# A change to a kernel

A Trainium2 kernel in raw Bass. Each change is traced through the code before it is run; then its result is given, and at the end why.

## The inputs

From the reference program:

~~~python
D_MODEL = 1024
BATCH = 1
SEQ = 128
DEPTH = 2
DEC_BATCH = 1
DEC_SEQ = 512
PAST_LEN = 128
GRID_W = 64
HEAD_DIM = 64
A_HEADS = 6
A_KV = 2
A_GRP = A_HEADS // A_KV
C_HEADS = 6
C_KV = 2
C_GRP = C_HEADS // C_KV
B_GROUPS = 4
B_GROUP_CH = 64
B_WIDTH = B_GROUPS * B_GROUP_CH
A_Q = A_HEADS * HEAD_DIM
A_KVW = A_KV * HEAD_DIM
C_Q = C_HEADS * HEAD_DIM
C_KVW = C_KV * HEAD_DIM
N_BRANCH = 3
WINDOW = 128
BLOCK = 128
CHUNK = 128
N_EXPERTS = 16
EXPERT_FF = 1024
CAP_FACTOR = 2
ROPE_THETA = 10000.0
ROPE_FREQS = HEAD_DIM // 4
EPS = 1e-6
SPLIT_SIZES = (A_Q, A_KVW, A_KVW, B_WIDTH, B_WIDTH, C_Q, C_KVW, C_KVW, N_BRANCH * D_MODEL)
SPLIT_IDX = tuple(int(i) for i in np.cumsum(SPLIT_SIZES)[:-1])
IN_WIDTH = sum(SPLIT_SIZES)
kernel_name = 'hybrid_diffusion_prefix_step'
_drawn_inputs = setup_inputs
def setup_inputs(seed: int = 0) -> dict:
    key = jax.random.key(seed)
    ks = iter(jax.random.split(key, 40))
    def nrm(shape, scale=1.0):
        return jax.random.normal(next(ks), shape, jnp.float32) * scale
    def gain(shape):
        return 1.0 + nrm(shape, 0.02)
    D, E, F = D_MODEL, N_EXPERTS, EXPERT_FF
    return {
        'x_prompt': nrm((BATCH, SEQ, D)),
        'x_sample': nrm((DEC_BATCH, DEC_SEQ, D)),
        'cache_a_k': nrm((DEC_BATCH, DEPTH, PAST_LEN, A_KV, HEAD_DIM)),
        'cache_a_v': nrm((DEC_BATCH, DEPTH, PAST_LEN, A_KV, HEAD_DIM)),
        'cache_c_k': nrm((DEC_BATCH, DEPTH, PAST_LEN, C_KV, HEAD_DIM)),
        'cache_c_v': nrm((DEC_BATCH, DEPTH, PAST_LEN, C_KV, HEAD_DIM)),
        'c': nrm((DEC_BATCH, D)),
        'c_ctx': nrm((D,)),
        'norm1_g': gain((DEPTH, D)),
        'w_mod': nrm((DEPTH, D, 6 * D), 0.5 * D ** -0.5),
        'b_mod': nrm((DEPTH, 6 * D), 0.01),
        'w_in': nrm((DEPTH, D, IN_WIDTH), D ** -0.5),
        'a_q_norm': gain((DEPTH, HEAD_DIM)),
        'a_k_norm': gain((DEPTH, HEAD_DIM)),
        'a_sink': nrm((DEPTH, A_HEADS), 0.5),
        'b_v_norm': gain((DEPTH, B_WIDTH)),
        'b_ws': nrm((DEPTH, B_GROUPS, CHUNK, CHUNK), CHUNK ** -0.5),
        'b_bs': gain((DEPTH, B_GROUPS, CHUNK)),
        'c_q_norm': gain((DEPTH, HEAD_DIM)),
        'c_k_norm': gain((DEPTH, HEAD_DIM)),
        'w_a_o': nrm((DEPTH, A_Q, D), A_Q ** -0.5),
        'w_b_o': nrm((DEPTH, B_WIDTH, D), B_WIDTH ** -0.5),
        'w_c_o': nrm((DEPTH, C_Q, D), C_Q ** -0.5),
        'w_out': nrm((DEPTH, D, D), D ** -0.5),
        'norm2_g': gain((DEPTH, D)),
        'w_router': nrm((DEPTH, D, E), D ** -0.5),
        'b_router': nrm((DEPTH, E), 0.01),
        'w_gate': nrm((DEPTH, E, D, F), D ** -0.5),
        'w_up': nrm((DEPTH, E, D, F), D ** -0.5),
        'w_down': nrm((DEPTH, E, F, D), F ** -0.5),
    }
def setup_inputs(seed=0):
    import zlib
    import numpy as np
    out = dict(_drawn_inputs(seed))
    spreads = {}
    factors = {'cache_a_k': 5.161,
     'cache_a_v': 4.39,
     'cache_c_k': 7.808,
     'cache_c_v': 7.114,
     'norm1_g': 2.931,
     'b_mod': 3.751,
     'a_q_norm': 8.0,
     'a_k_norm': 2.729,
     'a_sink': 8.0,
     'b_v_norm': 8.0,
     'b_bs': 8.0,
     'c_q_norm': 8.0,
     'c_k_norm': 2.906,
     'norm2_g': 6.106,
     'b_router': 8.0}
    for name, (base, spread) in spreads.items():
        noise = np.random.default_rng([zlib.crc32(name.encode()), seed]).standard_normal(out[name].shape)
        drawn = base * np.exp(spread * noise) if base else spread * noise
        out[name] = jnp.asarray(drawn.astype(out[name].dtype))
    for name, factor in factors.items():
        out[name] = (out[name] * factor).astype(out[name].dtype)
    return out
~~~

## The kernel

This version passes the check below. Parts that the changes do not touch are left out, as marked.

~~~python
from contextlib import ExitStack
import concourse.bass as bass
from concourse import mybir
D = 1024
KB = D // 128
NS = 4
NT = NS + 1
N = 128 * NT
DEPTH = 2
HD = 64
E = 16
CS, CP = 64, 16
CT = CS + CP
UB = 4
UNITS_E = 12 * E
AHEAD = 3
ERING = 5
FFC = 6
EPS = 1e-6
SCALE = HD ** -0.5
PARTS = [("gate", 0), ("up", 0)] + [p for e in range(E - 1) for p in (("gate", e + 1), ("down", e), ("up", e + 1))] + \
    [("down", E - 1)]
PART_NO = {p: i for i, p in enumerate(PARTS)}
TURNS_E = [("x", 0)] + [t for p in PARTS for t in ({"gate": [("x", 1)] if p[1] == 0 else [("h", p[1] - 1)],
                                                   "down": [("x", p[1] + 2)] if p[1] + 2 < E else [],
                                                   "up": []}[p[0]])] + [("h", E - 1)]
TURN_E = {t: i for i, t in enumerate(TURNS_E)}
TE = len(TURNS_E)
TURN_AT = {PART_NO[("gate", 0)]: ("x", 1)}
TURN_AT |= {PART_NO[("gate", e + 1)]: ("h", e) for e in range(E - 1)}
TURN_AT |= {PART_NO[("down", e)]: ("x", e + 2) for e in range(E - 2)}
QU, GV, WO = 7, 12, 4
WU = QU + GV + WO
NK = (2, 3, 3)
MC, MR = 8, 16
MODS = MC + MR
UNITS = 16
def unit(u):
    p, kv = divmod(u, 2)
    bi, item = divmod(p, 4)
    return 1 - bi, kv, item, 3 if item == 3 else 4, [4] if item == 3 else [0, 1, 2, 3, 5]
def span(u, b):
    br, kv, item, nt, blocks = unit(u)
    if item == 3 or br == 1 or b == 5:
        return 0, nt
    return max(b - 1, 0), min(b + 2, NS)
def score_steps(u):
    br, kv, item, nt, blocks = unit(u)
    return 1 if item == 3 else (5 if br else 4)
def weave(main, fill):
    out, k = [], 0
    for i, m in enumerate(main):
        out.append(m)
        while k < len(fill) and (k + 1) * len(main) <= (i + 1) * len(fill):
            out += fill[k]
            k += 1
    return out + [t for f in fill[k:] for t in f]
def attention(units):
    def first(u):
        return [("qt", u)] + [("s", u, i) for i in range(score_steps(u))]
    def second(u):
        blocks = unit(u)[4]
        out = []
        for i in range(len(blocks) + 1):
            if i < len(blocks):
                out.append(("st", u, blocks[i]))
            if i:
                out.append(("pv", u, blocks[i - 1]))
        return out
    out, late = first(units[0]) + [("mt", units[0])], []
    for i, u in enumerate(units):
        more = i + 1 < len(units)
        nxt = first(units[i + 1]) if more else []
        own = second(u)
        k = max(len(own) - 3, 1)
        out += weave(own[:k], [[t] for t in late + nxt]) + own[k:-1]
        if more:
            out.append(("mt", units[i + 1]))
        out += [own[-1], ("nm", u)]
        late = [("nt", u // 2)] if u % 2 else []
    return out + late
def steps(l):
    mods = [(l, j) for j in range(MC, MODS)] + ([(l + 1, j) for j in range(MC)] if l + 1 < DEPTH else [])
    pending = []
    def mod():
        if pending:
            return [("ms", *pending.pop())]
        if mods:
            pending.append(mods.pop(0))
            return [("mp", *pending[0])]
        return []
    def part(wu, *parts):
        return [("w", wu, i) for i in parts] if wu < WU else []
    s = []
    if l:
        s += part(0, 0, 1, 2, 3) + part(1, 0, 1, 2, 3)
    s += [("x", 0), ("x", 1), ("x", 2)]
    if l == 0:
        s += [("cond",), ("sq", 0), ("sq", 1)]
        for j in range(MC):
            s.append(("mp", l, j))
            if j:
                s.append(("ms", l, j - 1))
        s += [("ms", l, MC - 1)] + part(0, 0, 1, 2, 3)
    else:
        for i in range(8):
            s += mod()
        s += [("sq", 0), ("sq", 1)]
    s.append(("ht", 0))
    for t in range(NT):
        if t + 3 < NT:
            s.append(("x", t + 3))
        if t + 2 < NT:
            s.append(("sq", t + 2))
        if t + 1 < NT:
            s.append(("ht", t + 1))
        s.append(("q", 0, t))
        if l == 0 and t:
            s += part(1, t - 1)
    s.append(("tab",))
    for t in range(NT):
# ... lines 122 to 168 left out
    def gates(v0, v1, extra=()):
        extra, out = list(extra), []
        for v in range(v0, v1):
            for i in range(4):
                k = [("g", v, i // 2, i % 2)] + mod()
                if i >= 2:
                    k += part(QU + v + 1, 2 * i - 3)
                k.append(("p", v, i // 2, i % 2))
                if i in (1, 2):
                    k += part(QU + v + 1, 2 * i - 2)
                if i == 2 and v + 1 < GV:
                    k.append(("wo", v + 1))
                if extra:
                    k.append(extra.pop(0))
                out.append(k)
        return out
    f += gates(0, 4, [("na", 0, t) for t in range(NT)])
    s += weave(c, f)
    s.append(("kv", 1))
    f = gates(4, 8)
    a = attention(range(8, 16))
    for t in (("kt", 0, 0), ("kt", 0, 1), a.pop(0)):
        s.append(t)
        s += f.pop(0)
    s += weave(a, f)
    s += [("kv", 0), ("xb",), ("rf",)]
    for i, t in enumerate(t for k in gates(8, 12) for t in k):
        s.append(t)
        if i == 9:
            s.append(("rg",))
        if t[0] == "p" and t[3] == 1:
            s.append(("md", 2 * (t[1] % 4) + t[2]))
    s.append(("g1",))
    for w in range(2):
        for t in range(NT):
            s.append(("o", w, t))
            if t:
                s += part(QU + GV + w + 1, t - 1)
            if w == 0 and t:
                s += part(WU - 1, t - 1)
# ... lines 209 to 219 left out
STEPS = [steps(l) for l in range(DEPTH)]
ALL = [(l, *s) for l in range(DEPTH) for s in STEPS[l]]
def number(kinds):
    return {k: i for i, k in enumerate(k for k in ALL if k[1] in kinds)}
FG = number(("mp", "ms", "q", "g", "p", "o"))
def emptied_by_act(k):
    return k[1] in ("mp", "g") or k[1] == "q" and k[3] % 2 == 0
FA = {k: i for i, k in enumerate(k for k in FG if emptied_by_act(k))}
FD = {k: i for i, k in enumerate(k for k in FG if not emptied_by_act(k))}
FG_AT = list(FG)
TN = number(("ws", "kt", "qt", "mt", "nt", "sv", "ob"))
TN_AT = list(TN)
TA = {k: i for i, k in enumerate(k for k in TN if k[1] != "sv")}
TD = {k: i for i, k in enumerate(k for k in TN if k[1] in ("kt", "qt", "nt", "sv", "ob"))}
SN = number(("s",))
STN = number(("st",))
PVN = number(("pv",))
MO = number(("mp",))
MS_ROW = {k: i for i, k in enumerate(k for k in ALL if k[1] == "ms" and k[3] >= MC)}
GN = number(("g",))
PN = number(("p",))
MDN = number(("md",))
NSN = number(("ns",))
ON = number(("o",))
WN = number(("w",))
RN = number(("sq", "nr", "bn", "x1"))
def w_last(l, wu):
    if wu < QU:
        return FG[l, "q", wu, NT - 1]
    if wu < QU + GV:
        return FG[l, "g", wu - QU, 1, 1]
    return FG[l, "o", wu - QU - GV, NT - 1]
def w_slot(l, wu):
    return 2 if wu == WU - 1 else (l * (WU - 1) + wu) % 2
def w_before(l, wu):
    if wu == WU - 1:
        return FG[l, "p", GV - 1, 1, 1]
    if wu >= 2:
        return w_last(l, wu - 2)
    return w_last(l - 1, WU - 3 + wu) if l else None
def q_cols(u):
    return [("c", 0), ("c", 256), ("b", 256), ("b", 0), ("v", 0), ("a", 0), ("a", 256)][u]
EARLY = 5
def early(k):
    return k[0] == 0 and k[1] == "mp" and k[2] == 0 and k[3] < MC
MSLOT = [k for k in MO if not early(k)]
MSN = {k: i for i, k in enumerate(MSLOT)}
E_SLOT_N = [len(range(s, E * FFC, ERING)) for s in range(ERING)]
def w_part(k):
    return k[1] == "w" and k[3] == 0
def released(k):
    l, kind = k[:2]
    first = FG[0, "mp", 0, MC - 1 - EARLY] if l == 0 else -1
    if kind == "w":
        b = w_before(l, k[2])
        return first if b is None or l and k[2] < 2 else b
    if kind == "mp":
        if early(k):
            return FG[0, "mp", 0, k[3] - EARLY] if k[3] >= EARLY else -1
        return FG[MSLOT[MSN[k] - 1]] if MSN[k] else first
    if kind == "wo":
        return FG[l, "p", k[2] - 2, 1, 1] if k[2] >= 2 else first
    return FG[l, "q", 0, NT - 1]
LOADS = [sorted([k for k in ALL if k[0] == l and (k[1] in ("mp", "wo") or w_part(k))] + [(l, "vgain")], key=released)
         for l in range(DEPTH)]
def build(nc, A, outs, scratch):
    f32 = mybir.dt.float32
    f32r = mybir.dt.float32r
    u32 = mybir.dt.uint32
    ALU = mybir.AluOpType
    ACT = mybir.ActivationFunctionType
    AX = mybir.AxisListType
    y_prompt, y_sample, new_a_k, new_a_v, new_c_k, new_c_v = outs
    xs_d, xn_d, g_d, graw_d = scratch
    ctx = ExitStack()
    with ctx:
        def sem(name):
            return ctx.enter_context(nc.semaphore(name))
        end = [(nc.sbuf_base + 31) // 32 * 32]
        def place(name, at, shape, dt=f32):
            t = nc.alloc_sbuf_tensor_at(name, shape, dt, offset=int(at))
            return t
        def small(name, shape, dt=f32):
            n = 4
            for d in shape[1:]:
                n *= d
            at = end[0]
            end[0] += (n + 31) // 32 * 32
            return place(name, at, shape, dt)
        ident = small("ident", [128, 128])
        identr = small("identr", [128, 128], f32r)
# ... lines 311 to 341 left out
        K = 1024
# ... lines 343 to 361 left out
        WR = [place(f"WR{i}", w_at[i], [128, KB, 256]) for i in range(3)]
        WL = [place(f"WL{i}", w_at[i], [128, KB, 256], f32r) for i in range(3)]
        WH = [place(f"WH{i}", (z_hi, z_hi + 8 * K, z_yc + 8 * K)[i], [128, KB, 256], f32r) for i in range(3)]
        MW = place("MW", z_ring + 16 * K, [128, KB, 256])
        MWE = place("MWE", z_ht, [128, EARLY, KB, 256])
        WOR = place("WOR", z_wo, [128, 2, 3, 256])
        WOL = place("WOL", z_wo, [128, 2, 3, 256], f32r)
        WOH = place("WOH", z_wo + 6 * K, [128, 2, 3, 256], f32r)
        HTH = place("HTH", z_ht, [128, KB, N], f32r)
        HTL = place("HTL", z_ht + 20 * K, [128, KB, N], f32r)
        MG = place("MG", z_mg, [128, KB, N])
        YB = place("YB", z_mg, [128, NT, 512])
        TB = place("TB", z_mg + 10 * K, [128, 2, 4, NT, HD])
        SQA = place("SQA", z_mg, [128, 2, 512])
        TMA = place("TMA", z_gs + 2560, [128, 512])
        YC = place("YC", z_yc, [128, NT, 512])
        YA = place("YA", z_ya, [128, NT, 512])
        OBH = place("OBH", z_ob, [128, 2, N], f32r)
        OBL = place("OBL", z_ob + 5 * K, [128, 2, N], f32r)
        OCH = place("OCH", z_oc, [128, 3, N], f32r)
        OCL = place("OCL", z_oc + 7680, [128, 3, N], f32r)
        OAH = place("OAH", z_yc, [128, 3, N], f32r)
        OAL = place("OAL", z_yc + 7680, [128, 3, N], f32r)
        VS = place("VS", z_vs, [128, 2, NT + 1, 2, HD + 1])
# ... lines 386 to 389 left out
        P = place("P", z_p, [128, 3, 512])
        NP = place("NP", z_np, [128, NS, 128])
        MX = place("MX", z_mt, [128, 2, NS, 66], f32r)
        GS = place("GS", z_gs, [128, 2, 320])
        GT = place("GT", z_gs + 2560, [128, 320])
        XS = [place(f"XS{i}", z_oc + 4 * K * i, [128, D]) for i in range(3)]
        XN = [place(f"XN{i}", z_oc + 12 * K + 4 * K * i, [128, D]) for i in range(2)]
        HM = [place(f"HM{i}", (z_oc + 20 * K, z_qs)[i], [128, D]) for i in range(2)]
        SQC = place("SQC", z_p, [128, 2, 512])
        TMC = place("TMC", z_p + 4 * K, [128, 512])
        JUNK = place("JUNK", z_p, [128, D])
        ROPE = place("ROPE", z_ks, [128, 2, NT, HD])
        GAIN = place("GAIN", z_ks + 2560, [128, 4, HD])
        WSR = place("WSR", z_ks + 4 * K, [128, 4, 128])
        WST = place("WST", z_oc + 8 * K, [128, 4, 128])
        VGAIN = place("VGAIN", z_oc + 10 * K, [128, 256])
        SQB = place("SQB", z_oc + 3 * K, [128, NT * 256])
# ... lines 407 to 409 left out
        MTH = place("MTH", z_oc, [128, KB, N], f32r)
        MTL = place("MTL", z_oc + 20 * K, [128, KB, N], f32r)
# ... lines 412 to 415 left out
        XM = [place(f"XM{i}", z_ht + 20 * K + 4 * K * i, [128, D]) for i in range(2)]
        JUNK2 = place("JUNK2", z_ht + 28 * K, [128, D])
        G1 = place("G1", z_ht + 32 * K, [128, 2, D])
        UPD = place("UPD", z_wo, [128, 2, 256])
# ... lines 420 to 430 left out
        ER = [place(f"ER{i}", e_at[i], [128, 4, D]) for i in range(ERING)]
# ... lines 432 to 437 left out
        hh = place("hh", z_m + 23 * K, [CT, D])
        sil = place("sil", z_m + 27 * K, [CT, D])
        osc = place("osc", z_m + 31 * K, [CT, 2, D])
        g2bc = place("g2bc", z_m + 39 * K, [CT, D])
        assert z_m + 43 * K <= z_mg and z_oc + 64 * K <= z_end + 2048
        ps = ctx.enter_context(nc.psum_tensor("ps", [128, 8, 512], f32))
        w_in = [sem(f"w_in{i}") for i in range(3)]
        m_in = sem("m_in")
        early_in = [sem(f"early_in{i}") for i in range(EARLY)]
        wo_in = [sem(f"wo_in{i}") for i in range(2)]
        e_in = [sem(f"e_in{i}") for i in range(ERING)]
        x_in = [sem(f"x_in{i}") for i in range(3)]
        cond_in = sem("cond_in")
        col_in = sem("col_in")
        par_in = sem("par_in")
        PARS = 11
        const_ready = sem("const_ready")
        cond_silu = sem("cond_silu")
        cond_done = sem("cond_done")
        cond_ready = sem("cond_ready")
        fg_done = sem("fg_done")
        f_act = sem("f_act")
        f_dve = sem("f_dve")
        t_done = sem("t_done")
        t_act = sem("t_act")
        t_dve = sem("t_dve")
        row_saved = sem("row_saved")
        mod_ready = sem("mod_ready")
        sq_done = sem("sq_done")
        xn_ready = sem("xn_ready")
        hq_done = sem("hq_done")
# ... lines 469 to 528 left out
        ADDED = [0, 16 * E, 16 * E + 32 * E]
        def rows_in(l, t):
            if l:
                return xs_d[128 * t:128 * t + 128]
            return A["x_sample"][0, 128 * t:128 * t + 128] if t < NS else A["x_prompt"][0]
        def rows_out(l, t):
            if l < DEPTH - 1:
                return xs_d[128 * t:128 * t + 128]
            return y_sample[0, 128 * t:128 * t + 128] if t < NS else y_prompt[0]
        def w_filled(eng, l, wu):
            n = l + 1 if wu == WU - 1 else (l * (WU - 1) + wu) // 2 + 1
            eng.wait_ge(w_in[w_slot(l, wu)], 16 * n)
        def w_free(eng, l, wu):
            b = w_before(l, wu)
            if b is not None:
                eng.wait_ge(fg_done, b + 1)
        def raw_of(n):
            m = n // 2
            return m % ERING, m // ERING, ER[m % ERING][:, 2 * (n % 2):2 * (n % 2) + 2]
        def pair(v):
            return ("B", "C", "A")[v // 4]
        def turned_out(tok, low):
            if tok[0] == "ob":
                o, i = (OBH, OBL)[low], tok[1]
                if i < 2:
                    return o[:, i, 0:512], ps[:, 5]
                return o[:, 0:2, 512:640], ps[:, 5, 0:256].rearrange("p (g n) -> p g n", g=2)
            bi, item = divmod(tok[1], 4)
            o = ((OCH, OCL), (OAH, OAL))[bi][low]
            if item < 3:
                return o[:, item, 0:512], ps[:, 5]
            return o[:, 0:3, 512:640], ps[:, 5, 0:384].rearrange("p (g n) -> p g n", g=3)
        block = ctx.enter_context(nc.Block())
        @block.sync
        def _(sp):
            sp.dma_start(condrow[0:KB], A["c"][0].rearrange("(k p) -> k p", p=128)).then_inc(cond_in, 16)
            sp.dma_start(condrow[KB:2 * KB], A["c_ctx"].rearrange("(k p) -> k p", p=128)).then_inc(cond_in, 16)
            for l in range(DEPTH):
                def load(k):
                    if k[1] == "mp":
                        _, _, lm, j = k
                        src = A["w_mod"][lm, j].rearrange("p (k n) -> p k n", k=KB)
                        if early(k):
                            if j >= EARLY:
                                sp.wait_ge(fg_done, FG[0, "mp", 0, j - EARLY] + 1)
                            sp.dma_start(MWE[:, j % EARLY], src).then_inc(early_in[j % EARLY], 16)
                        else:
                            n = MSN[k]
                            if n:
                                sp.wait_ge(fg_done, FG[MSLOT[n - 1]] + 1)
                            sp.dma_start(MW[:, :, :], src).then_inc(m_in, 16)
                    elif k[1] == "w":
                        wu = k[2]
                        w_free(sp, l, wu)
                        if l and wu < 2:
                            sp.wait_ge(lo_ready, l * UNITS_E)
                        sp.dma_start(WR[w_slot(l, wu)][:, :, :],
                                     A["w_in_out"][l, wu].rearrange("p (k n) -> p k n", k=KB)
                                     ).then_inc(w_in[w_slot(l, wu)], 16)
                    elif k[1] == "vgain":
                        sp.wait_ge(hq_done, l * 4 * NT + 2 * NT)
                        par(VGAIN[:, :], A["b_v_norm"][l:l + 1].to_broadcast([128, 256]))
                    else:
                        v = k[2]
                        nk = NK[v // 4]
                        if v >= 2:
                            sp.wait_ge(fg_done, FG[l, "p", v - 2, 1, 1] + 1)
                        elif l:
                            sp.wait_ge(added, ADDED[l])
                        sp.dma_start(WOR[:, v % 2, 0:nk], A[f"w_o_{pair(v).lower()}"][l, v % 4].rearrange(
                            "p (k n) -> p k n", k=nk)).then_inc(wo_in[v % 2], 16)
                def par(dst, src):
                    sp.dma_start(dst, src).then_inc(par_in, 16)
                ahead = 2 if l else 0
                for k in LOADS[l][:ahead]:
                    load(k)
                if l:
                    sp.wait_ge(added, ADDED[l])
                if l == 0:
                    for k in LOADS[l][:EARLY]:
                        load(k)
                    ahead = EARLY
                    for d in range(DEPTH):
                        sp.dma_start(bcol[:, d], A["b_col"][d]).then_inc(col_in, 16)
                        sp.dma_start(ncol[:, d], A["n_col"][d]).then_inc(col_in, 16)
                par(ROPE[:, :, :, :], A["rope"])
                par(GAIN.rearrange("p a d -> p (a d)"), A["qk_gain"][l:l + 1].to_broadcast([128, 4 * HD]))
                par(WSR[:, :, :], A["b_ws"][l].rearrange("g p q -> p g q"))
                par(sink[:, :], A["a_sink"][l:l + 1].to_broadcast([128, 6]))
                par(brt[:, :], A["b_router"][l:l + 1].to_broadcast([128, E]))
                par(bs[:, :], A["b_bs"][l])
                par(ckraw[:, :, :], A["cache_k"][l])
                par(wr[:, :, :], A["w_router"][l].rearrange("(k p) n -> p k n", p=128))
                for br in range(2):
                    par(VS[:, br, NT, :, 0:HD], A["cache_v"][l, :, br].rearrange("p (v d) -> p v d", v=2))
                for k in LOADS[l][ahead:]:
                    load(k)
                for m in range(E * FFC):
                    if m == 0:
                        sp.wait_ge(fg_done, w_last(l, WU - 1) + 1)
                        sp.wait_ge(md_lo, (l + 1) * KB)
                    if m == 3:
                        sp.wait_ge(x_ready, (l + 1) * WO * NT)
                    if m == 4:
                        sp.wait_ge(xm_ready, (l + 1) * NT)
                    if m >= ERING:
                        sp.wait_ge(lo_ready, l * UNITS_E + 2 * (m - ERING) + 2)
                    p, e = PARTS[m // 2]
                    w = A[f"w_{p}"]
                    sp.dma_start(ER[m % ERING][:, :, :], w[l, e, m % 2].rearrange("p (k n) -> p k n", k=4)
                                 ).then_inc(e_in[m % ERING], 16)
        @block.gpsimd
        def _(pool):
            pool.memset(ident[:, :], 0.0).then_inc(pool_step, 1)
            pool.memset(maskf[:, :, :], 0.0).then_inc(pool_step, 1)
            pool.wait_ge(pool_step, 2)
            pool.affine_select(out=ident[:, :], in_=ident[:, :], compare_op=ALU.not_equal, fill=1.0, base=0,
                               pattern=[[-1, 128]], channel_multiplier=1).then_inc(const_ready, 1)
            pool.affine_select(out=maskf[:, 0], in_=maskf[:, 0], compare_op=ALU.is_ge, fill=-1.0e30, base=0,
                               pattern=[[1, 128]], channel_multiplier=-1).then_inc(const_ready, 1)
            pool.affine_select(out=maskf[:, 1], in_=maskf[:, 1], compare_op=ALU.is_ge, fill=-1.0e30, base=0,
                               pattern=[[-1, 128]], channel_multiplier=1).then_inc(const_ready, 1)
            for l in range(DEPTH):
                for tok in STEPS[l]:
                    kind = tok[0]
                    key = (l, *tok)
                    if kind == "ms" and tok[2] >= MC:
                        pool.wait_ge(f_dve, FD[key] + 1)
                        c = 256 * (tok[2] - MC)
                        pool.dma_start(graw_d[:, c:c + 256], rowb[:, :]).then_inc(row_saved, 16)
                    elif kind == "kv":
# ... lines 660 to 686 left out
                    elif kind == "g1":
                        pool.wait_ge(g_saved, 32 * (l + 1))
                        pool.wait_ge(fg_done, FG[l, "g", GV - 1, 1, 1] + 1)
                        for s in range(2):
                            pool.dma_start(G1[:, s], g_d[s, 0:1].to_broadcast([128, D])).then_inc(g1_in, 16)
                        pool.wait_ge(md_lo, KB * (l + 1))
                        for a in range(2):
                            for s in range(2):
                                pool.dma_start(M2[:, a, s], g_d[s, 1 + a:2 + a].to_broadcast([128, D])
                                               ).then_inc(m2_in, 16)
                    elif kind == "h2":
# ... lines 698 to 705 left out
                pool.sem_inc(moe_init, 1)
                pool.dma_start(g2bc[0:CS], g_d[0, 3:4, :].to_broadcast([CS, D])).then_inc(g2_in, 16)
                pool.dma_start(g2bc[CS:CT], g_d[1, 3:4, :].to_broadcast([CP, D])).then_inc(g2_in, 16)
                for n in range(AHEAD):
                    pool.wait_ge(hi_ready, l * UNITS_E + n + 1)
# ... lines 711 to 713 left out
                def gather(e):
                    if e >= 2:
                        pool.wait_ge(te_done, l * 2 * TE + 2 * TURN_E["x", e - 2] + 2)
                    pool.indirect_dma_start(xg[:, e % 2], None, xn_d,
                                            bass.IndirectOffsetOnAxis(ap=idxs[:, e:e + 1], axis=0)
                                            ).then_inc(xg_ready[e % 2], 16)
                def add(e):
                    pool.wait_ge(out_ready, l * E + e + 1)
                    pool.wait_ge(added, ADDED[l] + 16 * (1 + l // (DEPTH - 1)) * e)
                    o = osc[:, e % 2]
                    if l < DEPTH - 1:
                        pool.indirect_dma_start(xs_d, bass.IndirectOffsetOnAxis(ap=idxs[:, e:e + 1], axis=0), o, None,
                                                compute_op=ALU.add).then_inc(added, 16)
                    else:
                        pool.indirect_dma_start(y_sample[0], bass.IndirectOffsetOnAxis(ap=idxs[0:CS, e:e + 1], axis=0),
                                                o[0:CS], None, compute_op=ALU.add).then_inc(added, 16)
                        pool.indirect_dma_start(y_prompt[0], bass.IndirectOffsetOnAxis(ap=idxp[:, e:e + 1], axis=0),
                                                o[CS:CT], None, compute_op=ALU.add).then_inc(added, 16)
# ... lines 732 to 740 left out
        def _(pe):
# ... lines 742 to 745 left out
            def bank_of(key):
                n = FG[key]
                if n >= 2:
                    b = FG_AT[n - 2]
                    if b in FA:
                        pe.wait_ge(f_act, FA[b] + 1)
                    else:
                        pe.wait_ge(f_dve, FD[b] + 1)
                return 6 + n % 2
            def t_bank(key):
                n = TN[key]
                if n:
                    b = TN_AT[n - 1]
                    if b in TD:
                        pe.wait_ge(t_dve, TD[b] + 1)
                    else:
                        pe.wait_ge(t_act, TA[b] + 1)
            def turned(srcs):
                for i, s in enumerate(srcs):
                    last = nc.tensor.transpose(ps[:, 5, 128 * i:128 * i + 128], s, ident[:, :])
                last.then_inc(t_done, 1)
            def h_turn(n, src):
                for h in range(2):
                    pe.wait_ge(hq_free[h], n)
                    for k in range(4):
                        last = nc.tensor.transpose(ps[:, 2 + h, 128 * k:128 * k + 128],
                                                   src[:, 512 * h + 128 * k:512 * h + 128 * k + 128], ident[:, :])
                    last.then_inc(hq_done, 1)
            for l in range(DEPTH):
                for tok in STEPS[l]:
                    kind = tok[0]
                    key = (l, *tok)
                    if kind == "mp":
                        _, lm, j = tok
                        if early(key):
# ... lines 781 to 791 left out
                    elif kind == "ms":
                        _, lm, j = tok
                        pe.wait_ge(f_act, FA[l, "mp", lm, j] + 1)
                        bank = bank_of(key)
                        src = part[:, MO[l, "mp", lm, j] % 2]
                        if j < MC:
                            for c in range(2):
                                last = nc.tensor.matmul(ps[:, bank, 2 * c:2 * c + 2], src[:, 128 * c:128 * c + 128],
# ... lines 800 to 851 left out
                        _, w0, t = tok
                        if w0 == 0 and t == 0:
                            pe.wait_ge(md_lo, (l + 1) * KB)
                        wu = QU + GV + w0
                        bank = bank_of(key)
                        w = w_slot(l, wu)
                        c = slice(128 * t, 128 * t + 128)
                        for k in range(KB):
                            if t == 0 and k % 2 == 0:
                                pe.wait_ge(w_low, WN[l, "w", wu, k // 2] + 1)
                            for i, (a, b) in enumerate(((MTH, WH), (MTH, WL), (MTL, WH))):
                                last = nc.tensor.matmul(ps[:, bank, 0:256], a[:, k, c], b[w][:, k],
                                                        start=k == 0 and i == 0, stop=k == KB - 1 and i == 2)
                        last.then_inc(fg_done, 1)
                    elif kind == "ws":
                        pe.wait_ge(par_in, 16 * (l * PARS + PARS - 1))
                        t_bank(key)
                        turned([WSR[:, g] for g in range(4)])
                    elif kind == "kt":
                        _, br, i = tok
                        y = (YA, YC)[br]
                        if i == 0:
                            pe.wait_ge(y_ready, (2 * l + (2 - br)) * NT)
                        t_bank(key)
                        rows = [y[:, t, 384:512] for t in range(NT)] + [ckraw[:, br]]
                        turned(rows[0:4] if i == 0 else rows[4:6])
                    elif kind == "qt":
                        br, kv, item, nt, blocks = unit(tok[1])
                        y = (YA, YC)[br]
                        t_bank(key)
                        pairs = [(t, item) for t in range(nt)] if item < 3 else [(NS, g) for g in range(3)]
# ... lines 883 to 899 left out
                    elif kind == "s":
# ... lines 901 to 903 left out
                        if i == 0:
                            pe.wait_ge(t_act, TA[l, "qt", u] + 1)
                            if u % 8 == 0:
                                pe.wait_ge(t_dve, TD[l, "kt", br, 1] + 1)
# ... lines 908 to 939 left out
                        last.then_inc(s_done, 1)
                    elif kind == "mt":
                        u = tok[1]
                        nt = unit(u)[3]
# ... lines 944 to 948 left out
                        last.then_inc(t_done, 1)
                    elif kind == "st":
                        _, u, b = tok
                        br, kv, item, nt, blocks = unit(u)
                        n = STN[key]
                        if b == blocks[0]:
                            pe.wait_ge(t_dve, TD[l, "qt", u] + 1)
                            pe.wait_ge(t_act, TA[l, "mt", u] + 1)
                        pe.wait_ge(p_ready, max(n - 1, 0))
                        lo, hi = span(u, b)
# ... lines 959 to 970 left out
                        last.then_inc(st_done, 1)
                    elif kind == "pv":
                        _, u, b = tok
                        br, kv, item, nt, blocks = unit(u)
# ... lines 975 to 1066 left out
        def _(act):
            copy = lambda out, src, **kw: nc.scalar.activation(out, src, ACT.Copy, **kw)
            def root(out, src):
                nc.scalar.activation(out, src, ACT.Sqrt, bias=eps[:, :]).then_inc(rs_ready, 1)
# ... lines 1071 to 1074 left out
            for l in range(DEPTH):
                for tok in STEPS[l]:
# ... lines 1077 to 1085 left out
                    elif kind == "sq":
                        t = tok[1]
                        act.wait_ge(x_in[t % 3], 16 * (l * len(range(t % 3, NT, 3)) + t // 3 + 1))
                        nc.scalar.activation(JUNK[:, :], XS[t % 3][:, :], ACT.Square, scale=D ** -0.5,
                                             accum_out=st5[:, t:t + 1]).then_inc(sq_done, 1)
                        act.wait_ge(sq_done, l * NT + t + 1)
                        root(rs5[:, t:t + 1], st5[:, t:t + 1])
                    elif kind == "mp":
                        _, lm, j = tok
                        n = MO[key]
# ... lines 1096 to 1169 left out
                    elif kind == "kt":
                        _, br, i = tok
                        act.wait_ge(t_done, TN[key] + 1)
                        if i == 0 and br == 0:
                            act.wait_ge(st_done, STN[l, "st", 7, 4] + 1)
                        c = slice(0, 512) if i == 0 else slice(512, 768)
                        n = c.stop - c.start
                        copy(KS1[0:64, 0, c], ps[0:64, 5, 0:n])
                        copy(KS1[0:64, 1, c], ps[64:128, 5, 0:n])
                        copy(KS1[64:128, 1, c], ps[64:128, 5, 0:n]).then_inc(t_act, 1)
                    elif kind == "qt":
                        u = tok[1]
                        n = 128 * unit(u)[3]
                        half = slice(64 * (u % 2), 64 * (u % 2) + 64)
                        act.wait_ge(t_done, TN[key] + 1)
                        if u >= 2:
                            act.wait_ge(st_done, STN[l, "st", u - 2, unit(u - 2)[4][-1]] + 1)
                        copy(QS1[0:64, u % 2, 0:n], ps[half, 5, 0:n])
                        copy(QS1[64:128, u % 2, 0:n], ps[half, 5, 0:n]).then_inc(t_act, 1)
                    elif kind == "mt":
                        u = tok[1]
                        br, kv, item, nt, blocks = unit(u)
                        act.wait_ge(t_done, TN[key] + 1)
                        copy(QS2[64:65, u % 2, 0:128 * nt], ps[64:65, 5, 0:128 * nt], scale=-1.0).then_inc(t_act, 1)
                        if br == 0:
# ... lines 1195 to 1204 left out
                            last.then_inc(es_ready, 1)
                    elif kind == "st":
                        _, u, b = tok
                        n = STN[key]
# ... lines 1209 to 1256 left out
                def hi(n):
                    slot, load, raw = raw_of(n)
                    act.wait_ge(e_in[slot], 16 * (l * E_SLOT_N[slot] + load + 1))
                    if n >= UB:
                        act.wait_ge(unit_used, l * UNITS_E + n - UB + 1)
                    copy(w_hi[:, n % UB], raw).then_inc(hi_ready, 1)
                def turned_hi(kind, e):
                    i = TURN_E[kind, e]
                    dst = xT[:, e % 2] if kind == "x" else hT
                    for h in range(2):
                        act.wait_ge(te_done, l * 2 * TE + 2 * i + h + 1)
                        copy(dst[:, 0, 4 * h:4 * h + 4], ps[:, 6 + h, 0:4 * CT].rearrange("p (k n) -> p k n", k=4)
                             ).then_inc(te_hi, 1)
# ... lines 1270 to 1289 left out
        def _(dve):
            steps_ = [0]
            TT, TS, STT = nc.vector.tensor_tensor, nc.vector.tensor_scalar, nc.vector.scalar_tensor_tensor
            def mark(ins):
                steps_[0] += 1
                ins.then_inc(dve_step, 1)
            def done(behind=0):
                dve.wait_ge(dve_step, steps_[0] - behind)
            def link(ins):
                mark(ins)
                done()
# ... lines 1301 to 1310 left out
            for l in range(DEPTH):
                for tok in STEPS[l]:
# ... lines 1313 to 1321 left out
                    elif kind == "ms":
                        _, lm, j = tok
                        dve.wait_ge(fg_done, FG[key] + 1)
                        bank = 6 + FG[key] % 2
                        if j < MC:
                            dve.wait_ge(col_in, 64)
                            a, k = divmod(2 * j, KB)
                            TT(modcol[:, lm, a, k:k + 2], ps[:, bank, 0:4].rearrange("p (k s) -> p k s", s=2),
                               bcol[:, lm, 2 * j:2 * j + 2, None].to_broadcast([128, 2, 2]), ALU.add
                               ).then_inc(f_dve, 1)
                        else:
                            dve.wait_ge(row_saved, 16 * MS_ROW[key])
                            nc.vector.tensor_copy(rowb[:, :], ps[0:2, bank, 0:256]).then_inc(f_dve, 1)
                        if (lm, j) == (l + 1, MC - 1) or (lm, j) == (0, MC - 1):
                            dve.wait_ge(f_dve, FD[key] + 1)
                            STT(modcol[:, lm, 1], modcol[:, lm, 1], 1.0, ncol[:, lm, :, None].to_broadcast([128, KB, 2]),
                                ALU.add, ALU.mult).then_inc(mod_ready, 1)
                    elif kind == "w":
                        _, wu, i = tok
                        s = w_slot(l, wu)
                        c = slice(2 * i, 2 * i + 2)
                        dve.wait_ge(w_high, WN[key] + 1)
                        TT(WL[s][:, c], WR[s][:, c], WH[s][:, c].bitcast(f32), ALU.subtract).then_inc(w_low, 1)
                    elif kind == "wo":
                        v = tok[1]
                        nk = NK[v // 4]
                        dve.wait_ge(wo_high, l * GV + v + 1)
                        TT(WOL[:, v % 2, 0:nk], WOR[:, v % 2, 0:nk], WOH[:, v % 2, 0:nk].bitcast(f32), ALU.subtract
                           ).then_inc(wo_low, 1)
                    elif kind == "tab":
                        dve.wait_ge(par_in, 16 * (l * PARS + PARS - 1))
                        link(TS(sink8[:, :], sink[:, :], 1.0 / SCALE, None, ALU.mult))
                        for a in range(4):
                            TT(TB[:, 0, a], ROPE[:, 0], GAIN[:, a:a + 1].to_broadcast([128, NT, HD]), ALU.mult)
                            s5 = ROPE[:, 1].rearrange("p t (a b c) -> p t a b c", a=2, b=2)
                            o5 = TB[:, 1, a].rearrange("p t (a b c) -> p t a b c", a=2, b=2)
                            g4 = GAIN[:, a].rearrange("p (a b c) -> p a b c", a=2, b=2)
                            for b in range(2):
                                TT(o5[:, :, :, b], s5[:, :, :, b],
                                   g4[:, None, :, 1 - b].to_broadcast([128, NT, 2, 16]), ALU.mult)
                        TS(MX[:, :, :, :].rearrange("p a t n -> p (a t n)"), ROPE[:, :, :, :].rearrange(
                            "p a t n -> p (a t n)")[:, 0:2 * NS * 66], 0.0, None, ALU.mult)
                        link(nc.vector.memset(VS[:, :, :, :, HD:HD + 1], 1.0))
                    elif kind == "ht":
                        t = tok[1]
                        s = 0 if t < NS else 1
# ... lines 1368 to 1401 left out
                    elif kind == "na":
# ... lines 1403 to 1407 left out
                        yh = y.rearrange("p (h d) -> p h d", h=8)
                        link(TT(yh, yh, rs8[:, 8 * t:8 * t + 8, None].to_broadcast([128, 8, HD]), ALU.mult))
                        y5 = y.rearrange("p (h a b c) -> p h a b c", h=8, a=2, b=2)
                        t5 = tm[:, :].rearrange("p (h a b c) -> p h a b c", h=8, a=2, b=2)
                        for i, (h0, n) in enumerate(((0, 6), (6, 2))):
                            s4 = TB[:, 1, 2 * br + i, t].rearrange("p (a b c) -> p a b c", a=2, b=2)
                            for b in range(2):
                                mark(TT(t5[:, h0:h0 + n, :, b], y5[:, h0:h0 + n, :, 1 - b],
                                        s4[:, None, :, b].to_broadcast([128, n, 2, 16]), ALU.mult))
                        done()
                        for i, (h0, n) in enumerate(((0, 6), (6, 2))):
                            mark(TT(yh[:, h0:h0 + n], yh[:, h0:h0 + n],
                                    TB[:, 0, 2 * br + i, t:t + 1].to_broadcast([128, n, HD]), ALU.mult))
                        done()
                        TT(y, y, tm[:, :], ALU.add).then_inc(y_ready, 1)
                    elif kind == "bn":
                        dve.wait_ge(gelu_done, 2 * l + 2)
                        nc.vector.tensor_reduce(st4[:, :], SQB[:, :].rearrange("p (h d) -> p h d", h=4 * NT),
                                                axis=AX.X, op=ALU.add).then_inc(st4_ready, 1)
                        dve.wait_ge(par_in, 16 * (l * PARS + PARS))
                        v = YB[:, :, 256:512]
                        link(TT(v, v, VGAIN[:, None, :].to_broadcast([128, NT, 256]), ALU.mult))
                        dve.wait_ge(rs_ready, RN[key] + 1)
                        link(nc.vector.reciprocal(rs4[:, :], rs4[:, :]))
                        for t in range(NT):
                            vt = YB[:, t, 256:512].rearrange("p (g c) -> p g c", g=4)
                            last = TT(vt, vt, rs4[:, 4 * t:4 * t + 4, None].to_broadcast([128, 4, HD]), ALU.mult)
                        last.then_inc(v_ready, 1)
                    elif kind == "sv":
                        dve.wait_ge(t_done, TN[key] + 1)
                        if tok[1] == 0:
                            dve.wait_ge(v_ready, l + 1)
                        for i, t in enumerate(range(2 * tok[1], min(2 * tok[1] + 2, NT))):
                            for g in range(4):
                                u = YB[:, t, 64 * g:64 * g + 64]
# ... lines 1443 to 1445 left out
                    elif kind == "kt":
# ... lines 1447 to 1457 left out
                        TT(KS1[64:128, 1, c], ps[64:128, 5, 0:n], KS1[64:128, 1, c].bitcast(f32),
                           ALU.subtract).then_inc(t_dve, 1)
                    elif kind == "qt":
                        u = tok[1]
                        n = 128 * unit(u)[3]
# ... lines 1463 to 1466 left out
                    elif kind == "s":
# ... lines 1468 to 1479 left out
                        if i == score_steps(u) - 1:
                            dve.wait_ge(s_red, n + 1)
                            g = l * UNITS + u
                            if g >= 2:
                                dve.wait_ge(t_act, TA[list(k for k in TA if k[1] == "mt")[g - 2]] + 1)
                            out = MX[:, u % 2, 0:nt, 64]
                            if br and item < 3:
# ... lines 1487 to 1497 left out
                            dve.wait_ge(mx_ready, l * UNITS + u + 1)
                    elif kind == "nm":
                        u = tok[1]
                        br, kv, item, nt, blocks = unit(u)
                        p = u // 2
                        dve.wait_ge(pv_done, PVN[l, "pv", u, blocks[-1]] + 1)
                        o = ps[:, 4, 0:65 * nt].rearrange("p (t n) -> p t n", t=nt)
                        if br == 0:
# ... lines 1506 to 1512 left out
                        TT(NP[:, 0:nt, HD * kv:HD * kv + HD], o[:, :, 0:HD],
                           rden[:, 0:nt, None].to_broadcast([128, nt, HD]), ALU.mult).then_inc(n_ready, 1)
                    elif kind in ("nt", "ob"):
                        dve.wait_ge(t_act, TA[key] + 1)
# ... lines 1517 to 1572 left out
                dve.wait_ge(rt_done, l + 1)
                bc = lambda a: a[:, :, None].to_broadcast([128, NT, E])
                link(TT(aff[:, :, :], ps[:, 4, 0:NT * E].rearrange("p (t e) -> p t e", t=NT),
                        brt[:, None, :].to_broadcast([128, NT, E]), ALU.add))
                link(nc.vector.tensor_reduce(rmax[:, :], aff[:, :, :], axis=AX.X, op=ALU.max))
                TT(aff[:, :, :], aff[:, :, :], bc(rmax), ALU.subtract).then_inc(lg_ready, 1)
# ... lines 1579 to 1606 left out
                def lo(n):
                    dve.wait_ge(hi_ready, l * UNITS_E + n + 1)
                    TT(w_lo[:, n % UB], raw_of(n)[2], w_hi[:, n % UB].bitcast(f32), ALU.subtract).then_inc(lo_ready, 1)
                def turned_lo(kind, e):
                    i = TURN_E[kind, e]
                    dst = xT[:, e % 2] if kind == "x" else hT
                    for h in range(2):
                        dve.wait_ge(te_hi, l * 2 * TE + 2 * i + h + 1)
                        TT(dst[:, 1, 4 * h:4 * h + 4], ps[:, 6 + h, 0:4 * CT].rearrange("p (k n) -> p k n", k=4),
                           dst[:, 0, 4 * h:4 * h + 4].bitcast(f32), ALU.subtract).then_inc(te_free, 1)
# ... lines 1617 to 1634 left out
                dve.wait_ge(lo_ready, l * UNITS_E + AHEAD)
                for p in range(len(PARTS)):
                    for q in range(4):
                        n = 4 * p + q
# ... lines 1639 to 1644 left out
                    if p == PART_NO["up", E - 1]:
                        after_part(p)
                        turned_lo("h", E - 1)
                after_part(len(PARTS) - 1)
def kernel(**inputs):
    import numpy as np
# ... lines 1651 to 1653 left out
    def units(w, rows=KB):
        n = w.shape[2] // 256
        return w.reshape(DEPTH, rows, 128, n, 256).transpose(0, 3, 2, 1, 4).reshape(DEPTH, n, 128, rows * 256)
# ... lines 1657 to 1691 left out
    for k, v in a.items():
        arrays[f"in_{k}"] = np.ascontiguousarray(v)
        aps[k] = nc.dram_tensor(f"in_{k}", v.shape, f32, kind="ExternalInput").ap()
    shapes = [(1, 128, D), (1, 512, D)] + [(1, DEPTH, 128, 2, HD)] * 4
    outs = [nc.dram_tensor(f"out_{i}", s, f32, kind="ExternalOutput").ap() for i, s in enumerate(shapes)]
    scratch = [nc.dram_tensor(n, s, f32, kind="Internal").ap()
# ... lines 1698 to 1702 left out
~~~

## The check

Each version is built for the chip and then run in the instruction-level simulator with its race detector on. The run must end, and the outputs must be finite and agree with the reference within bounds. A version can fail by a data race, a semaphore race, a deadlock, NaN or inf, wrong values, a read of memory that it has not written, or a refusal by the build. The simulator fills memory that was never written with NaN and refuses most reads of bytes that still belong to an earlier tile.

## Change 1, to the kernel above

~~~diff
--- before.py
+++ after.py
@@ -55,6 +55,17 @@
             out += fill[k]
             k += 1
     return out + [t for f in fill[k:] for t in f]
+LOAD = {"st": 10, "pv": 9, "s": 6, "qt": 4, "mt": 4, "nt": 4, "nm": 0}
+def weave_by_load(main, fill):
+    total = sum(LOAD[m[0]] for m in main)
+    out, k, at = [], 0, 0
+    for m in main:
+        out.append(m)
+        at += LOAD[m[0]]
+        while k < len(fill) and (k + 1) * total <= at * len(fill) + total // 2:
+            out += fill[k]
+            k += 1
+    return out + [t for f in fill[k:] for t in f]
 def attention(units):
     def first(u):
         return [("qt", u)] + [("s", u, i) for i in range(score_steps(u))]
@@ -103,7 +114,7 @@
                 s.append(("ms", l, j - 1))
         s += [("ms", l, MC - 1)] + part(0, 0, 1, 2, 3)
     else:
-        for i in range(8):
+        for i in range(3):
             s += mod()
         s += [("sq", 0), ("sq", 1)]
     s.append(("ht", 0))
@@ -183,14 +194,14 @@
                 out.append(k)
         return out
     f += gates(0, 4, [("na", 0, t) for t in range(NT)])
-    s += weave(c, f)
+    s += weave_by_load(c, f)
     s.append(("kv", 1))
     f = gates(4, 8)
     a = attention(range(8, 16))
     for t in (("kt", 0, 0), ("kt", 0, 1), a.pop(0)):
         s.append(t)
         s += f.pop(0)
-    s += weave(a, f)
+    s += weave_by_load(a, f)
     s += [("kv", 0), ("xb",), ("rf",)]
     for i, t in enumerate(t for k in gates(8, 12) for t in k):
         s.append(t)
@@ -278,7 +289,7 @@
             return FG[0, "mp", 0, k[3] - EARLY] if k[3] >= EARLY else -1
         return FG[MSLOT[MSN[k] - 1]] if MSN[k] else first
     if kind == "wo":
-        return FG[l, "p", k[2] - 2, 1, 1] if k[2] >= 2 else first
+        return FG[l, "p", k[2] - 2, 1, 1] if k[2] >= 2 else FG[l, "mp", l, MC + 1] if l else first
     return FG[l, "q", 0, NT - 1]
 LOADS = [sorted([k for k in ALL if k[0] == l and (k[1] in ("mp", "wo") or w_part(k))] + [(l, "vgain")], key=released)
          for l in range(DEPTH)]
@@ -599,7 +610,7 @@
                             "p (k n) -> p k n", k=nk)).then_inc(wo_in[v % 2], 16)
                 def par(dst, src):
                     sp.dma_start(dst, src).then_inc(par_in, 16)
-                ahead = 2 if l else 0
+                ahead = 4 if l else 0
                 for k in LOADS[l][:ahead]:
                     load(k)
                 if l:
~~~

### Trace

1. The diff in order.
   - Hunk 1: adds `LOAD` and `weave_by_load`, a build-time interleave of step tokens.
   - Hunk 2: layer 1 calls `mod()` three times before `("sq", 0)` instead of eight. This moves `mp`/`ms` tokens, hence FG numbers, banks 6 and 7, `part`, `rowb` and `MW`.
   - Hunk 3: both attention weaves use the new function. This moves gate tokens against attention tokens.
   - Hunk 4: `released` of `wo` 0 and 1 in layer 1 becomes `FG[l, "mp", l, MC + 1]`. It affects only the sort of `LOADS[1]`.
   - Hunk 5: in layer 1 four loads, not two, are issued before `sp.wait_ge(added, ADDED[l])`. It touches `WR`, `MW`, perhaps `WOR`.

2. Hunk 1, operands. `attention` emits `qt`, `s`, `mt`, `st`, `pv`, `nm` and `nt`, and `LOAD` has all seven. In the second weave, `kt` is emitted separately and `a.pop(0)` only removes a `qt`, so `a` raises no KeyError. How `c` is made is in left-out lines. Each fill item is emitted once, in order, and leftovers are appended, so no token is lost.

3. Hunk 3, how far tokens move. Branch-C units 0..7: six have 18 tokens (load 4+30+4+50+45 = 133) and two have 6 tokens (4+6+4+10+9 = 33). With four `nt` that is 124 tokens and load 798+66+16 = 880. Question: does fill fall behind `nt` 0, which writes `OCL` at `z_oc + 7680` over bytes that also hold `WST` and `SQB`? Before `nt` 0 come 7+18+18+1 = 44 tokens, so with it the fraction is 45/124 = 0.363. By load it is (40+133+133+10+4)/880 = 320/880 = 0.364, plus half a fill item. Fill is level or slightly ahead there, not later.

4. Same hunk, the last trip. The last fill item comes once `at` reaches total − total/(2F), so the final `pv`, `nm` and `nt` can follow it. Does any fill read what the trailing `nt` writes? In the first weave the printed fill is gates(0,4), and `pair(v)` there is B. Gates(4,8) read OC, after the whole first weave and `("kv", 1)`. Gates(8,12) read OA, after the second weave. `("na", 0, t)` finishes inside the first fill, before `("kt", 0, 0)`. These uses stay on the correct side.

5. Numbering after the move. `FG`, `TN`, `TA`, `TD`, `STN` and `PVN` all come from `number` over `ALL`. `bank_of` waits for the emptier of FG n−2, chosen by `b in FA`. `t_bank` waits for the previous TN token's emptier. A reordered token therefore gets a new bank and threshold together. The hard-coded counts seen (`p_ready` by `STN`, `y_ready` by branch, `mx_ready` by unit) concern sequences whose internal order is unchanged.

6. Hunk 2, counts. Layer 1 has `MODS-MC` = 16 modulation units, which need 32 calls. Now 3 come early, then gates(0,4) give 16 and gates(4,8) give 16, 35 in all. All 16 rows are made before `("rf",)` and `("rg",)`. Layer 0 has no initial calls and gets its first 16 units from exactly 32 such calls, if the left-out section adds none, so layer 1 is not later than layer 0.

7. Hunk 2, odd count. The three calls are `mp` 8, `ms` 8, `mp` 9, so `ms` 9 is pending across the `q` 0 steps. Is its data overwritten? PE reads `part[:, MO[...] % 2]`, and the next `mp` is emitted only after `ms` 9, since `mod` pops `pending` first. `mp` 9's PSUM bank is guarded by `f_act` for FG n+2. The placement of `part` is left out, so an alias cannot be excluded from printed lines; in layer 0 a pending unit already spans gate and attention tokens.

8. Hunk 4, sorting `LOADS[1]`. `w` 0 and `w` 1 have release −1. `mp` 8 has the FG of the last layer-0 `MSLOT` entry; `mp` 9 has FG of (1,mp,1,8); `mp` 10, `wo` 0 and `wo` 1 tie at FG of (1,mp,1,9). `w` 2 and `vgain` have FG of the last `q` 0. The first four are thus `w` 0, `w` 1, `mp` 8, `mp` 9. `WOR` is not written before `added`; without hunk 4 it would have been the third load.

9. Hunk 5, deadlock question. `mp` 9's load waits `fg_done` for `mp` 8, and the `par` loads now queue behind it. Does PE `mp` 8 need a `par`? The printed steps before it in layer 1 are `w` parts and `x` 0..2. `tab` and the par waits come later. `ms` 8 takes `f_act`, `f_dve`, `fg_done` and `row_saved` only. `w` 0 and `w` 1 are loaded first, so ACT and DVE can pass their parts. `added` is raised by gpsimd after layer-0 experts, which need nothing from these SP entries. No cycle results. Afterwards `mp` 10 waits for `mp` 9, whose load is already issued. The `wo` loads may follow `mp` 10 in the tie; their users come after `mp` 9. Later, `mp` 11 has the FG of `mp` 10, now in a late step, and sorts behind `w` 2, so no early weight load waits on it.

10. Hunk 5, memory question. `MW` is at `z_ring + 16 * K`, 8 KiB long, and is now written before layer 0's adds finish. Does an expert buffer still live there? `e_at`, `w_hi` and `xg` placements are left out. If it belongs to an `ER` slot, SP has already passed `sp.wait_ge(lo_ready, l * UNITS_E)` = 192 for `w` 0, on the same sequencer. Each `lo` read follows its `hi` through `hi_ready`, so all ring reads are complete and all fills landed. The earlier `MW` reads are closed by `fg_done` of the last `MSLOT` entry. The name `z_ring` and `m == 0` waiting for the last `o` fit an ER placement over `WR` and `MW`. The named buffers `hh`, `sil`, `osc` and `g2bc` sit at `z_m` offsets instead.

11. Semaphore check on `m_in`. One `MW` load is outstanding at a time, because each waits for the previous `mp` on PE, which waited for its data. The Trainium skill warns that DMAs in flight sharing a semaphore can meet each other's thresholds; that overlap does not arise here. `w_in[0]` and `w_in[1]` counts are unchanged.

12. Weighing. No printed line gives a fault. The riskiest new access is the early `MW` write of `mp` 8 during the end of layer 0's experts. The `lo_ready` wait of 192 passed for `w` 0 closes it if `MW` lies under the expert ring. Remaining doubt is the hidden layout, the position of left-out fill tokens, and the make-up of `c`. A data race would be the likeliest failure; the forecast is that the version passes.

Verdict before the run: it passes the check (chance of passing: 77 in 100).

### Result

The version failed with a semaphore race.

~~~text
SemaphoreRace: SP (I-540) increments semaphore 121:par_in from 336 to 352 and is not ordered after DVE (I-22072)'s wait for it >= 336, which can be met by SP (I-521) (incremented it to 192), SP (I-522) (incremented it to 208), SP (I-523) (incremented it to 224), SP (I-524) (incremented it to 240), SP (I-525) (incremented it to 256), SP (I-526) (incremented it to 272), SP (I-527) (incremented it to 288), SP (I-528) (incremented it to 304), SP (I-529) (incremented it to 320), SP (I-530) (incremented it to 336) and also by SP (I-522) (incremented it to 208), SP (I-523) (incremented it to 224), SP (I-524) (incremented it to 240), SP (I-525) (incremented it to 256), SP (I-526) (incremented it to 272), SP (I-527) (incremented it to 288), SP (I-528) (incremented it to 304), SP (I-529) (incremented it to 320), SP (I-530) (incremented it to 336) and this update: on hardware the wait may pass afte
~~~

## Trying a fix

The message, cut at its end, says SP's I-540 raises `par_in` from 336 to 352 unordered after DVE's wait for 336. Layer 0 leaves 176; I-521 to I-530 are layer 1's ten early parameter loads and I-540 is `VGAIN`, so it can stand in for one still in flight. Its `hq_done` wait says nothing of them. Formerly `mp` 8's load followed them, and its return through `m_in` and `fg_done`, awaited for `mp` 9, was likely the order. `ahead = 4` puts `w` 0, `w` 1, `mp` 8 and `mp` 9 before them; waits for `mp` 10 and `w` 2 then prove only those older loads. The eleventh increment must follow the first ten. A `par_in` wait at `vgain` states this for both layers and keeps the early loads; no other printed `par_in` increment needs it.

~~~diff
--- before.py
+++ after.py
@@ -598,4 +598,5 @@
                                      ).then_inc(w_in[w_slot(l, wu)], 16)
                     elif k[1] == "vgain":
+                        sp.wait_ge(par_in, 16 * (l * PARS + PARS - 1))
                         sp.wait_ge(hq_done, l * 4 * NT + 2 * NT)
                         par(VGAIN[:, :], A["b_v_norm"][l:l + 1].to_broadcast([128, 256]))
~~~

SP now counts 160 in layer 0 and 336 in layer 1 before it issues `VGAIN`, so neither the DVE nor the PE wait can borrow its increment. The ten loads are issued earlier on SP and need nothing behind this wait, so no cycle arises and no count changes. The remaining risk is a hidden fault of the early `MW` loads or of `part` against buffers placed in left-out lines; a pass is more likely. Chance of passing: 80 in 100.

The patched version passed the check.

The run bears out that `VGAIN`'s increment lacked an order; it does not test which edge gave it before. The try's "must follow the first ten" is stricter than the rule: an order after the waits for them would serve too. That account, marked likely, rests on the left-out PE lines of `mp`. The patch cures the fault (the patched version was not run on a chip) and keeps all five hunks. It gives up SP's freedom to issue `VGAIN` and later loads while a parameter load is in flight. No other printed place needs mending.

## Why change 1 failed

The rule is the Trainium skill's, on its DMA page: with two DMAs in flight on one semaphore, a threshold can pass before the earlier one has landed. Where DMAs raise the semaphore, as here, an increment that a wait does not count is safe only when it is ordered after the wait or after the increments that the wait counted. Before the change, the second held, likely through `mp` 8's load behind the parameters. A chip could read stale `ROPE` in `tab`, though the timing is unlikely (not run).

The trace in hindsight. Step 9 is the miss. It notes that "the `par` loads now queue behind it", yet asks only about deadlock. Step 11 cites the warning on shared semaphores but applies it to `m_in` and `w_in`; no step computes `16 * (l * PARS + PARS - 1)` beside the eleventh `par`. It was assumed that moving loads ahead leaves the `par_in` waits alone.

The order of step 8, continued, shows it: ten SP instructions follow the parameters (five waits, five DMAs), the last being `VGAIN`. By the printed lines `mp` 10 and `w` 2 are consumed after the last `q` 0, and likely `wo` 0 and `wo` 1 too. Hunk 2 has a part in this: with eight calls of `mod()`, `mp` 10 would be consumed before the q phase, and SP's wait for it before `mp` 11's load would likely have given the order again. Step 5 calls the hard-coded counts that it saw safe without listing `par_in`. Step 12 is therefore false where it says "No printed line gives a fault", and it ranks the early `MW` write as the riskiest access. The patched version keeps that early write and passes the check.

Step 3 has a slip: the first part of unit 0 weighs 4+30+4 = 38, not 40, so the sum is 318 and the fraction 0.361, just under 0.363. The half item still keeps the fill level, so its conclusion stands.

To carry over. When DMA loads are moved ahead of others, or their consumers later, list every wait below a semaphore's final count and find what orders the next increment of that semaphore after the wait, or after the DMAs that the wait counts.
